# A change to a kernel

A Trainium2 kernel in raw Bass. Each change is traced through the code before it is run; then its result is given, and at the end why.

## The inputs

From the reference program:

~~~python
D_MODEL = 2048
BATCH = 1
SEQ = 256
DEPTH = 2
N_A = DEPTH // 2
N_B = DEPTH - N_A
A_QK_DIM = 128
A_V_DIM = 2 * A_QK_DIM
A_HEADS = D_MODEL // A_V_DIM
A_WIDTH = A_HEADS * A_V_DIM
B_HEAD_DIM = 128
B_HEADS = D_MODEL // B_HEAD_DIM
B_WIDTH = B_HEADS * B_HEAD_DIM
BLOCK = 128
NEG = -1e30
EPS = 1e-5
DN_ALPHA = (2.0 * DEPTH) ** 0.25
DN_BETA = (8.0 * DEPTH) ** -0.25
DEPTH_2 = 1
GRID_W = 64
CTX_LEN = 256
N_MIXERS = 2
S5_GROUP = 16
S5_GROUPS = D_MODEL // S5_GROUP
S5_STATE = 64
S5_DT_MIN = 0.001
S5_DT_MAX = 0.1
HG_HEADS = 16
HG_DK = D_MODEL // HG_HEADS
HG_DV = D_MODEL // HG_HEADS
HG_CHUNK = 32
MLP_HIDDEN = 4 * D_MODEL
NORM_EPS = 1e-6
_drawn_inputs = setup_inputs
def setup_inputs(seed=0):
    out = dict(first_inputs(seed))
    for name, value in second_inputs(seed + 1).items():
        if name != "x":
            out[name + "_2"] = value
    return out
def setup_inputs(seed=0):
    import zlib
    import numpy as np
    out = dict(_drawn_inputs(seed))
    spreads = {}
    factors = {'b_mod': 5.731,
     'a_lam_q1': 7.892,
     'a_lam_k1': 8.0,
     'a_lam_q2': 8.0,
     'a_lam_k2': 6.597,
     'a_subln_g': 25.873,
     'kv_b_mod': 8.0,
     'ctx_2': 83.456,
     'c_ctx_2': 158.848,
     'norm_mix_pre_2': 3.799,
     'norm_mix_post_2': 4.011,
     'norm_mlp_pre_2': 3.584,
     'norm_mlp_post_2': 4.133,
     's5_a_re_2': 200.0,
     's5_a_im_2': 3.732,
     's5_log_dt_2': 4.764,
     's5_b_re_2': 4.348,
     's5_b_im_2': 4.294,
     's5_c_re_2': 4.315,
     's5_c_im_2': 4.269}
    for name, (base, spread) in spreads.items():
        noise = np.random.default_rng([zlib.crc32(name.encode()), seed]).standard_normal(out[name].shape)
        drawn = base * np.exp(spread * noise) if base else spread * noise
        out[name] = __import__('jax').numpy.asarray(drawn.astype(out[name].dtype))
    for name, factor in factors.items():
        out[name] = (out[name] * factor).astype(out[name].dtype)
    return out
~~~

## The kernel

This version passes the check below. Parts that the changes do not touch are left out, as marked.

~~~python
import math
from contextlib import ExitStack
import concourse.bass as bass
from concourse import mybir
F32 = mybir.dt.float32
F32R = mybir.dt.float32r
ALU = mybir.AluOpType
ACT = mybir.ActivationFunctionType
AX = mybir.AxisListType.X
MUL, ADD, SUB, MAX, MIN = ALU.mult, ALU.add, ALU.subtract, ALU.max, ALU.min
D = 2048
KT = 16
# ... lines 13 to 21 left out
class Turns:
    def __init__(self):
        self.at, self.turn, self.had = {}, {}, {}
    def use(self, key, group, dmas=1):
        k = self.turn.get(group, 0)
        self.turn[group] = k + 1
# ... lines 28 to 32 left out
        self.sems, self.n, self.own = sems, {}, None
    def up(self, name):
        self.n[name] = self.n.get(name, 0) + 1
        self.own = (self.sems[name], self.n[name])
        return self.sems[name], 1
# ... lines 38 to 41 left out
MOD_END = {g: max(j for j, (h, _) in enumerate(MODS) if h == g) for g, _ in MODS}
MOD_FIRST = {g: min(j for j, (h, _) in enumerate(MODS) if h == g) for g, _ in MODS}
MOD_GROUPS = sorted(MOD_END, key=MOD_END.get)
MOD_OFF = {"m2": 0, "m2x": 96, "m0": 128, "kv": 176, "m1": 208}
MOD_OF = {"m0s": "m0", "m0g": "m0", "m2a": "m2", "m2b": "m2", "m2c": "m2", "m1s": "m1", "m1g": "m1", "kv": "kv"}
# ... lines 47 to 52 left out
N_PRE, NT, NG = 12, 5, 4
TILES_FIRST, TILES_B, TILE_M2A = 24, 36, 166
U_TILES = 8
G_TILES = {1 + 10 * p + s: (16 * (N_PRE + 1 + p) + 2 * s, 16 * (N_PRE + 1 + p) + 2 * s + 2) for p in range(3) for s in range(8)}
GATE_OUT = {9 + 10 * p: N_PRE + 1 + p for p in range(3)}
# ... lines 58 to 64 left out
def tiles_by(part):
    return TILES_B + -(-(16 * N_PRE - TILES_B) * part // 96)
KK_AFTER = [min(16 * N_PRE, tiles_by(6 * (ch + 1)) + 2) for ch in range(16)]
def mod_done(group):
    return MOD_GROUPS.index(group) + 1
def tables():
    ring, bank = Turns(), Turns()
# ... lines 72 to 82 left out
    def tile(i):
        pn, k = divmod(i, 16)
        if k == 0:
            for b in range(2):
                bank.use(("proj", pn, b), GD if pn < N_PRE else GL)
        if k % 4 == 0:
            ring.use(("proj", pn, k // 4), slots)
# ... lines 90 to 97 left out
    for i in range(16 * N_PRE):
# ... lines 99 to 108 left out
    bank.use(("fu",), GC)
    for i in range(U_TILES):
        tile(16 * N_PRE + i)
    bank.use(("ss", 0), GC)
    for pc in range(8):
        tile(16 * N_PRE + U_TILES + pc)
        bank.use(("u", 0, pc), GC)
# ... lines 116 to 165 left out
    for pc in range(8):
        bank.use(("u", 1, pc), GC)
# ... lines 168 to 184 left out
            for q in range(4):
                bank.use(("bc", "mlp" if n == NS - 3 else "mix", q), GC)
        if n == N_MLP - 1:
            for k in range(8):
                bank.use(("xt", "mlp", k), GA)
    return ring, bank
def build(nc, A, out):
    ctx = ExitStack()
    with ctx:
        ring_t, bank_t = tables()
        names = ["rows", "x", "ctx", "hc", "kk", "lam", "sub", "b", "c", "ar", "ai", "dt", "ms0", "ms1", "cl0", "cl1", "toep", "out", "bcg", "bcb",
# ... lines 196 to 202 stand in the diff
        S = {n: ctx.enter_context(nc.semaphore(n)) for n in names}
        LANDED = [ctx.enter_context(nc.semaphore(f"ring{i}_landed")) for i in range(NSLOT)]
        FILLED = [ctx.enter_context(nc.semaphore(f"bank{i}_filled")) for i in range(7)]
        EMPTIED = [ctx.enter_context(nc.semaphore(f"bank{i}_emptied")) for i in range(7)]
        def landed(*key):
            i, n = ring_t.at[key]
            return LANDED[i], 16 * n
        def filled(*key):
            i, n = bank_t.at[key]
            return FILLED[i], n
        def emptied(*key):
# ... lines 214 to 217 left out
        def bank(*key):
            return banks[bank_t.at[key][0]]
        sb = lambda name, n: ctx.enter_context(nc.sbuf_tensor(name, [128, n], F32))
        sbr = lambda name, n: ctx.enter_context(nc.sbuf_tensor(name, [128, n], F32R))
# ... lines 222 to 230 left out
        st = sb("st", 256)
        cpad = sb("cpad", 512)
        ROWS = sb("mod_rows", 512)
        first = ctx.enter_context(ExitStack())
# ... lines 235 to 239 left out
        BBD = sb1("BBD", 512)
# ... lines 241 to 254 left out
        banks = [ctx.enter_context(nc.psum_tensor(f"bank{i}", [128, 512], F32)) for i in range(8)]
# ... lines 256 to 307 left out
        def M(name, a, n=16):
            return MODC[:, MOD_OFF[name] + a:MOD_OFF[name] + a + n]
# ... lines 310 to 317 left out
        def mod_c(j):
            group = MODS[j][0]
            return slice(1, 3) if group == "m2a" else slice(1, 2) if MOD_OF[group] == "m2" else slice(0, 1)
# ... lines 321 to 340 left out
        bd = BBD[:, :].rearrange("p (d r m) -> p d r m", d=8, r=2)
        win = A["a_w_in"][0]
        GXB = [sm[:, 0:512], reg(R3 + 2560, 512)]
        def stage(pnl):
            i, before = pnl % 3, pnl // 3
            return sm[:, 512 + 512 * i:1024 + 512 * i], f"st{i}", before
        def proj_dst(pnl):
            which, loc = pnl // 8, pnl % 8
            if which < 2:
                return proj_d[which][:, 512 * loc:512 * loc + 512]
            return proj_d[which].rearrange("p (t n) -> p t n", t=2)[:, loc % 2, 512 * (loc // 2):512 * (loc // 2) + 512]
        distm = L1[:, 0:512].rearrange("p (t s) -> p t s", t=2)
        negm = L1[:, 512:1024].rearrange("p (t s) -> p t s", t=2)
# ... lines 354 to 360 stand in the diff
        vmats = [y.rearrange("p (d r m) -> p d r m", d=4, r=2) for y in vrows]
        bls = [(reg(R3, 512), reg(R3 + 512, 512)), (reg(R3 + 1024, 512), reg(R3 + 1536, 512))]
        bt = reg(R3 + 2048, 512)
        stA, stB = SF[:, 0:256], SF[:, 256:512]
        t_1, t_2 = sm[:, 512:768], sm[:, 768:1024]
        def half2(y):
            return y.rearrange("p (r d) -> p r d", r=2)
        xv = tok2(0)
        UL = LT[:, 0:4096].rearrange("p (g c) -> p g c", c=32)
# ... lines 370 to 376 stand in the diff
        to_chunk = sm[:, 1168:1424].rearrange("p (s a t c) -> p s a t c", s=2, a=4, t=2)
        of_row = sm[:, 1696:1704]
        y_mlp_rows = reg(4096, 2048)
        def row_of(run, q):
            return HC[:, q, :].rearrange("p (e g h) -> p e g h", e=2, h=16), HT[run][:, :, :, q, :]
        qT, kT = (kmaj(4096), kmaj(24576)), (kmaj(12288), kmaj(16384))
        vN, gN, oN = (tok2(8192), tok2(0)), (tok2(0), tok2(20480)), (tok2(24576), tok2(20480))
        h_raw = {"q": kmaj(24576), "k": kmaj(16384)}
        bcA, lnG, lnB = reg(24576, 2048), reg(26624, 2048), MSB[:, :]
        res_tmp = sm[:, 0:512]
        exb = [MSB[:, 0:512], MSB[:, 1024:1536]]
        wk = L2[:, 0:1536].rearrange("p (i x) -> p i x", i=3)
# ... lines 389 to 421 left out
        PW, PG = HL[:, 1152:1152 + 512 * NT], WHI[:, 0:512 * NG]
        yN = y_mlp[:, :].rearrange("p (t n) -> p t n", t=2)
        aN = N1[:, :].rearrange("p (t n) -> p t n", t=2)
        SQ = sm[:, 0:1024]
# ... lines 426 to 442 left out
        def tile_hi(i):
            at, n = (PW, NT) if i < 16 * N_PRE else (PG, NG)
# ... lines 445 to 456 left out
        part_no = {key: i + 1 for i, key in enumerate(part_of)}
# ... lines 458 to 470 left out
        def sync_program(sp):
# ... lines 472 to 489 left out
            def tile(i):
                if i % 4 == 0:
                    load(("proj", i // 16), win, 0, 512 * (i // 16), i % 16 // 4)
# ... lines 493 to 496 left out
            for pn in range(N_PRE):
# ... lines 498 to 500 left out
            load_w(("proj", N_PRE), win, 0, 512 * N_PRE)
# ... lines 502 to 511 left out
            sp.wait_ge(S["blm"], 32)
# ... lines 513 to 577 left out
        def gpsimd_program(g):
# ... lines 579 to 601 left out
            for r_, nm in enumerate(("re", "im")):
                by_pair(reg(R1 + 2048 * r_, 2048), A[f"s5_b_{nm}_2"][0].rearrange("d g p h -> d g (p h)"), "b")
            for r_, nm in enumerate(("re", "im")):
# ... lines 605 to 608 left out
            for i, n in enumerate(("a_lam_q1", "a_lam_k1", "a_lam_q2", "a_lam_k2")):
                g.dma_start(lamv[:, 128 * i:128 * i + 128], A[n].to_broadcast([128, 128])).then_inc(S["lam"], 16)
            sent = 1
            for ch in range(16):
# ... lines 613 to 615 left out
                for g2 in range(2):
                    for r_ in range(2):
                        g.tensor_copy(bd[64 * g2:64 * g2 + 64, :, r_, 16 * g2:16 * g2 + 16],
                                      Bb[64 * g2:64 * g2 + 64, r_, d0:d0 + 8, :]
                                      ).then_inc(*o.up("bd" if g2 and r_ else "pool"))
# ... lines 621 to 623 left out
                while sent < N_PRE and 16 * sent + 20 < tiles_by(6 * ch + 6):
# ... lines 625 to 627 left out
                g.wait_ge(S["clm"], ch + 1)
                g.dma_start(dst[:, :, 0, :], clrv[:, :, oo:oo + 128]).then_inc(S[f"cl{ch % 2}"], 16)
                g.dma_start(dst[:, :, 1, :], cliv[:, :, oo:oo + 128]).then_inc(S[f"cl{ch % 2}"], 16)
                if ch == 15:
                    rows = A["ctx_2"][0].rearrange("(c q) (a n) -> a c q n", q=8, a=4)
                    for a_ in range(4):
                        g.dma_start(HC[32 * a_:32 * a_ + 32], rows[a_]).then_inc(S["ctx"], 16)
            for pn in range(sent, N_PRE):
# ... lines 636 to 639 left out
            def masks():
                g.wait_ge(*filled("proj", 15, 1))
                for t2 in range(2):
# ... lines 643 to 653 left out
                    g.affine_select(out=tri[:, t2, :], in_=tri[:, t2, :], compare_op=ALU.is_ge, fill=0.0,
                                    base=-128 * t2, pattern=[[1, 256]], channel_multiplier=-1).then_inc(*o.up("mask"))
            for b in range(32):
                if b in (0, *GATE_OUT):
                    pn = GATE_OUT.get(b, N_PRE)
# ... lines 659 to 683 left out
            for t2 in range(2):
                g.wait_ge(S["ln"], 3 + t2)
                for a_ in range(4):
                    p0 = 32 * a_ + 16 * t2
                    g.dma_start(HC[p0:p0 + 16], xv[:, t2, 512 * a_:512 * a_ + 512]).then_inc(S["hc"], 16)
# ... lines 689 to 691 left out
        def scalar_program(a):
# ... lines 693 to 695 left out
            def copy(dst, src, *to):
                return a.copy(dst, src).then_inc(*(to or o.up("act")))
# ... lines 698 to 700 left out
            def own():
                a.wait_ge(*o.own)
            def rsqrt(dst, var, tmp, r):
                a.wait_ge(S["var"], r + 1)
                act(tmp, var, ACT.Ln)
                own()
                act(dst, tmp, ACT.Exp, *o.up("rs0"), scale=-0.5)
# ... lines 708 to 742 left out
            def finish(n):
# ... lines 744 to 746 left out
                if kind == "q":
                    for j, b in enumerate(bs_):
# ... lines 749 to 751 left out
                elif kind == "g":
                    for j, b in enumerate(bs_):
# ... lines 754 to 757 left out
                elif kind == "k":
                    for j, b in enumerate(bs_):
# ... lines 760 to 762 left out
                elif kind == "v":
                    if p == 0:
                        a.wait_ge(S["x_out"], 16)
                    for j, b in enumerate(bs_):
                        a.wait_ge(*filled("step", n, j))
                        copy(vN[1][:, j, cs], b, *empty("step", n, j))
                elif kind == "value":
                    for j, b in enumerate(bs_):
# ... lines 771 to 774 left out
                elif kind == "gate":
                    for j, b in enumerate(bs_):
# ... lines 777 to 780 left out
                elif kind == "out" and gr == 0:
                    for j, b in enumerate(bs_):
                        a.wait_ge(*filled("step", n, j))
                        copy(yN[:, j, cs], b, *empty("step", n, j))
                elif kind == "in":
                    i = 2 * (4 * gr + p)
                    for j, b in enumerate(bs_):
                        a.wait_ge(*filled("step", n, j))
                        if i:
                            a.wait_ge(S["hid"], i + j - 1)
                        act(SQ[:, 512 * j:512 * j + 512], b, ACT.Relu, *empty("step", n, j))
                    for j in range(2):
# ... lines 793 to 799 stand in the diff
            act(tc[:, 2:4], tc[:, 0:2], ACT.Exp, *o.up("dtexp"))
            def mod(j):
                a.wait_ge(*filled("mod", j))
                if j:
                    a.wait_ge(S["mod_sum"], j)
                copy(ROWS[:, :], bank("mod", j)[:, :], *empty("mod", j))
            for j in range(8):
                mod(j)
            def split_in(which, raw_, acol_, bcol_, n_scol, dst, first=8 * NS):
                for k2 in turned_in(which, raw_, acol_, bcol_, n_scol):
                    if k2 > 1:
                        a.wait_ge(*emptied("xt", which, k2 - 3))
# ... lines 812 to 818 left out
            split_in(0, x_raw, sc1, M("m0", 0), 1, PHk)
            def tile(i):
                if i % 4 == 0:
                    a.wait_ge(*landed("proj", i // 16, i % 16 // 4))
                if i == 16 * N_PRE:
                    a.wait_ge(S["clm"], 16)
                elif i >= 16 * N_PRE + NG:
                    a.wait_ge(*tile_done(i - NG))
                elif NT <= i < 16 * N_PRE:
                    a.wait_ge(*tile_done(i - NT))
                copy(tile_hi(i), tile_raw(i), *o.up("thi"))
# ... lines 830 to 834 left out
            def project(pnl):
# ... lines 836 to 840 left out
                if which == 3:
                    if pnl > 25:
                        a.wait_ge(*emptied("proj", (pnl - 2) // 2, pnl % 2))
                    act(GXB[pnl % 2], b[:, :], ACT.Sigmoid, *o.up("gsig"))
# ... lines 845 to 849 left out
                else:
                    copy(buf, b[:, :], *empty(*key))
            for i in range(16 * N_PRE + NT):
                if i < 16 * N_PRE:
                    tile(i)
                pn, k = divmod(i - NT, 16)
                if pn == 1 and k < 8:
                    state(2 * k)
                    state(2 * k + 1)
                if pn >= 0 and k == 15:
                    project(2 * pn)
                    project(2 * pn + 1)
# ... lines 862 to 868 stand in the diff
                a.wait_ge(S["rstd"], run + 1)
                for q in range(1, 8, 2):
                    src, dst = row_of(run, q)
                    for e in range(2):
                        act(dst[:, e], src[:, e], ACT.Copy, *o.up("turn_a" if e else "act"), scale=rsu[:, q:q + 1])
            for i in range(NG):
                tile(16 * N_PRE + i)
# ... lines 876 to 889 stand in the diff
            project(2 * N_PRE + 1)
            def v_out(key, dst, d0):
                n = dst.shape[-1]
                bv = bank(*key)[:, 0:64 * n].rearrange("p (d r c) -> p d r c", r=2, c=32)
                dv = dst if d0 < 64 else dst[:, ::-1]
                a.wait_ge(*filled(*key))
                for r_ in range(2):
                    copy(dv[:, :, r_, :].rearrange("p k d -> p d k"), bv[:, :, r_, :],
                         *(empty(*key) if r_ else o.up("act")))
            for b in range(33):
                if b in GATE_OUT:
                    project(2 * GATE_OUT[b])
                    project(2 * GATE_OUT[b] + 1)
                if 1 < b < 32:
                    a.wait_ge(S[f"ms{b % 2}"], 16 * (b // 2))
                    a.wait_ge(*filled("vc", b - 2))
                for r in range(2 if b < 32 else 0):
                    a.wait_ge(*filled("bl", b, r))
                    copy(vmats[b % 2][:, :, r, :], bank("bl", b, r)[:, :].rearrange("p (d m) -> p d m", d=4), *empty("bl", b, r))
                for i in range(*G_TILES.get(b + 1, (0, 0))):
                    tile(i)
                if b:
                    v_out(("vc", b - 1), Vc[:, :, :, 4 * b - 4:4 * b], 4 * b - 4)
                if b in MOD_AT_BL:
                    mod(MOD_AT_BL[b])
            for s in range(2):
                a.wait_ge(S[f"ms{s}"], 16 * 16)
            for t in range(20):
                if 0 <= t - 4 < 16:
                    i = t - 4
                    h, t2 = i // 2, i % 2
                    b = bank("ao", i)
                    a.wait_ge(*filled("ao", i))
                    copy(oN[0][:, t2, 256 * h:256 * h + 256], b[:, 0:256])
                    own()
                    act(MSB[:, 1792:2048], b[:, 0:256], ACT.Square, *empty("ao", i),
                        accum_out=ssq_a[:, 2 * h + t2:2 * h + t2 + 1])
                if 0 <= t - 1 < 16:
                    i = t - 1
# ... lines 929 to 931 left out
                        act(p[:, c, :], p[:, c, :], ACT.Exp, *o.up("aexp" if c else "act"), bias=s_[:, c:c + 1],
                            accum_out=s_[:, 2 + c:3 + c])
            rsqrt(st[:, 192:208], ssq_a, st[:, 224:240], 1)
            for h in range(4):
                w_hi(h)
            to_T(0)
            bcast("m0g", bcA)
            for n in range(N_W1):
                if n == N_Q:
                    rsqrt(st[:, 6:8], st[:, 4:6], st[:, 8:10], 2)
                    for j in MOD_AT_LN[0]:
                        mod(j)
                    split_in("q", h_raw["q"], sc1, M("m1", 0), 2, AHk, 8 * n)
                elif n == N_K:
                    a.wait_ge(*filled("step", N_K - 1, 1))
                    split_in("k", h_raw["k"], sc1, M("kv", 0), 3, AHk)
                    a.wait_ge(S["zt"], 1)
                    act(tz, tz, ACT.Exp)
                    own()
                    act(tz, tz, ACT.Ln, *o.up("zl"), bias=1.0)
                round_of(n, n in (N_Q - 1, N_W1 - 1))
                if n in MOD_AT_STEP:
                    mod(MOD_AT_STEP[n])
            for t in range(35):
                if 0 <= t - 2 < 32:
                    i = t - 2
                    w_ = 128 * (i % 2 + 1)
                    a.wait_ge(*filled("ft", i))
# ... lines 960 to 978 left out
            for t2 in range(2):
                a.wait_ge(S["ln"], 3 + t2)
                act(y_mlp_rows, xv[:, t2, :], ACT.Square, *o.up("sq" if t2 else "act"), accum_out=ss_lat[:, t2:t2 + 1])
# ... lines 982 to 984 left out
            turn(1)
# ... lines 986 to 1037 left out
                    a.wait_ge(S["gx"], q + 1)
                    act(e_, e_, ACT.Sigmoid, *o.up("gs"), scale=2.0 * GELU_C)
                    a.wait_ge(S["gz"], q + 1)
                    in_hi(HHk, zT, q)
                if t < 4:
                    if t == 0:
                        a.wait_ge(*emptied("z", 6))
                    own()
                    act(reg(8192 + 1024 * t, 1024), reg(4096 + 1024 * t, 1024), ACT.Square, *o.up("gq"))
            for n in range(N_GLU, N_MLP):
                round_of(n)
                if n == N_GLU + 2:
                    bcast("mix", row_mix)
                if n % 2 == 0 and n > N_GLU:
                    squares((n - N_GLU) // 2 - 1)
            squares(3)
            rsqrt(st[:, 0:2], st[:, 2:4], st[:, 4:6], 5)
            for t2 in range(2):
                a.wait_ge(S["xres"], t2 + 1)
                own()
                act(junk_mix, xv[:, t2, :], ACT.Square, *o.up("xsq"), accum_out=st[:, 2 + t2:3 + t2])
            rsqrt(st[:, 0:1], st[:, 2:3], st[:, 4:5], 6)
            rsqrt(st[:, 1:2], st[:, 3:4], st[:, 5:6], 7)
            a.wait_ge(S["xn"], 1)
            split_in("mlp", raw, pcol, M("m2", 48), 4, HHk)
            for n in range(N_MLP, NS):
                round_of(n)
                if n in MOD_AT_STEP:
                    mod(MOD_AT_STEP[n])
                if n == NS - 3:
# ... lines 1068 to 1073 left out
        def vector_program(v):
            o = Order(S)
            def tt(dst, x, y, op, *to):
                return v.tensor_tensor(dst, x, y, op).then_inc(*(to or o.up("dve")))
            def ts(dst, x, s1, s2, o1, o2, *to):
                if s2 is None:
                    return v.tensor_scalar(dst, x, s1, None, o1).then_inc(*(to or o.up("dve")))
                return v.tensor_scalar(dst, x, s1, s2, o1, o2).then_inc(*(to or o.up("dve")))
# ... lines 1082 to 1084 left out
            def copy(dst, src, *to):
                return v.tensor_copy(dst, src).then_inc(*(to or o.up("dve")))
# ... lines 1087 to 1091 left out
            def own():
                v.wait_ge(*o.own)
            def newton(dst, var, tmp, r, *to):
                v.wait_ge(S["rs0"], r + 1)
                tt(tmp, dst, dst, MUL)
                own()
                tt(tmp, tmp, var, MUL)
                own()
                ts(tmp, tmp, -0.5, 1.5, MUL, ADD)
                own()
                tt(dst, dst, tmp, MUL, *to)
            def turned_in(which, dst, acol_, bcol_):
                for k2 in range(0, 8, 2):
# ... lines 1105 to 1107 left out
                    for j in range(2):
                        k = 2 * k2 + j
                        ts(dst[:, k, :], bank("xt", which, k2)[:, 256 * j:256 * j + 256], acol_[:, k:k + 1], bcol_[:, k:k + 1],
# ... lines 1111 to 1144 left out
            def finish(n):
# ... lines 1146 to 1148 left out
                if kind in ("wout0", "wout1"):
                    for j, b in enumerate(bs_):
# ... lines 1151 to 1156 left out
                        v.bn_stats(bs[:, j, p, :], xv[:, j, cs]).then_inc(*o.up("dve"))
                elif kind == "g":
                    for j, b in enumerate(bs_):
# ... lines 1160 to 1166 left out
                elif kind == "out" and gr:
                    for j, b in enumerate(bs_):
# ... lines 1169 to 1173 left out
                elif kind == "in":
                    i = 2 * (4 * gr + p)
                    for j in range(2):
                        sq = SQ[:, 512 * j:512 * j + 512]
                        v.wait_ge(*emptied("step", n, j))
                        tt(sq, sq, sq, MUL, *o.up("relu2"))
# ... lines 1180 to 1198 left out
            def project(pnl):
# ... lines 1200 to 1204 left out
                v.wait_ge(S["gsig"], pnl - 23)
# ... lines 1206 to 1215 left out
            ts(ctmp, C("c", 0, 48), -80.0, None, MAX, None, *o.up("cin"))
            v.wait_ge(S["cexp"], 1)
            ts(ctmp, ctmp, 1.0, None, ADD, None)
# ... lines 1219 to 1227 left out
            def discretise():
# ... lines 1229 to 1232 left out
                for g in range(2):
                    h = slice(g * 64, g * 64 + 64)
                    ts(zr[:, h], are[:, h], tc[:, 2 + g:3 + g], sc0, MUL, MUL)
                    ts(zi[:, h], aim[:, h], tc[:, 2 + g:3 + g], sc0, MUL, MUL)
                own()
                ts(wr, zr, 1.0 / 6, 1.0, MUL, ADD)
                ts(wi, zi, 1.0 / 6, None, MUL, None)
                for n in (5, 4, 3, 2):
# ... lines 1241 to 1252 left out
                    ts(wr, ta, 1.0 / n, 1.0, MUL, ADD)
                    ts(wi, tb, 1.0 / n, None, MUL, None)
# ... lines 1255 to 1268 left out
                for _ in range(DOUBLINGS):
# ... lines 1270 to 1277 left out
                    ts(wi, wi, 2.0, None, MUL, None)
# ... lines 1279 to 1301 left out
                ts(lbr, wr, 1.0, None, ADD, None)
# ... lines 1303 to 1312 left out
                for tau in range(9):
                    for r_, cur in enumerate((curr, curi)):
# ... lines 1315 to 1321 left out
                    if tau == 8:
                        copy(LR8[:, 0:128], curr)
                        copy(LR8[:, 128:256], curr)
                        ts(LS8[:, 0:128], curi, -1.0, None, MUL, None)
# ... lines 1326 to 1340 left out
            for _ in discretise():
                pass
            mod_bias("m0s")
            own()
            ts(sc1, M("m0", 16), 1.0, None, ADD, None, *o.up("scol"))
            split_in(0, x_raw, sc1, M("m0", 0), PHk, PLk, "pre")
            split = {"n": 0}
            def tiles(n):
                for i in range(split["n"], n):
                    v.wait_ge(S["thi"], i + 1)
                    tt(tile_lo(i), tile_raw(i), tile_hi(i), SUB, *o.up("tlo"))
                    if i == TILE_M2A:
# ... lines 1353 to 1358 stand in the diff
                return x.unsqueeze(2).to_broadcast([128, 128, 16])
            tiles(TILES_FIRST)
            v.wait_ge(*emptied("st", "b", 7))
            own()
            tt(tmpb, bT[:, 1], bcw(tci), MUL)
            tiles(TILES_FIRST + 2)
            v.wait_ge(*filled("st", "c", 7))
            tt(Bb[:, 0], bT[:, 0], bcw(tcr), MUL)
            tiles(TILES_FIRST + 4)
            own()
            tt(Bb[:, 0], Bb[:, 0], tmpb, SUB)
            tiles(TILES_FIRST + 6)
            own()
            tt(tmpb, bT[:, 0], bcw(tci), MUL)
            tiles(TILES_FIRST + 8)
            tt(Bb[:, 1], bT[:, 1], bcw(tcr), MUL)
            tiles(TILES_FIRST + 10)
            own()
            tt(Bb[:, 1], Bb[:, 1], tmpb, ADD, *o.up("Bbar"))
            tiles(TILES_B)
            v.wait_ge(S["sub"], 16)
            ts(SUBG[:, :], SUBG[:, :], 1.0 - LAM_INIT, None, MUL, None)
# ... lines 1381 to 1422 left out
            for ch in range(16):
# ... lines 1424 to 1426 left out
                for part in cmul(cT[:, 0], cT[:, 1], L1v, 8, 9, 8 * ch, *cl_bufs[ch % 2], ct, True, "clm"):
                    tiles(tiles_by(6 * ch + part))
# ... lines 1429 to 1435 left out
            v.reduce_sum(ls[:, 1:2], lamv[:, 256:384], AX).then_inc(*o.up("lamx"))
            v.wait_ge(S["lame"], 1)
            tt(nlam, ls[:, 3:4], ls[:, 2:3], SUB)
            own()
            ts(nlam, nlam, -LAM_INIT, None, ADD, None)
# ... lines 1441 to 1443 left out
            def u_piece(run, pc):
                gs = slice(16 * pc, 16 * pc + 16)
                v.wait_ge(*filled("u", run, pc))
                y = u_of[run][:, gs, :]
                tt(y, bank("u", run, pc)[:, :].rearrange("p (g c) -> p g c", g=16), by_group(run, 0, gs), MUL, *empty("u", run, pc))
                own()
                tt(y, y, by_group(run, 1, gs), ADD, *o.up("u_made"))
            def u_norm(run):
                v.wait_ge(*filled("ss", run))
                copy(varu, bank("ss", run)[:, 0:8], *empty("ss", run))
                own()
                ts(varu, varu, 1.0 / D, 1e-6, MUL, ADD, *o.up("var"))
                newton(rsu, varu, tmpu, (0, 4)[run], *o.up("rstd"))
            def turn(run):
                v.wait_ge(S["rstd"], run + 1)
                for q in range(0, 8, 2):
                    src, dst = row_of(run, q)
                    for e in range(2):
                        ts(dst[:, e], src[:, e], rsu[:, q:q + 1], None, MUL, None, *o.up("turn_v" if e else "dve"))
            copy(spread, ident[:, :].rearrange("p (b h) -> p b h", h=16).unsqueeze(2).to_broadcast([128, 8, 8, 16]), *o.up("fu"))
            tiles(16 * N_PRE + U_TILES)
# ... lines 1465 to 1479 stand in the diff
            def bl(b):
                if b > 1:
                    v.wait_ge(*filled("bl", b - 2, 1))
                for _ in cmul(Bb[:, 0], Bb[:, 1], L2v, 4, 8, 4 * b, *bls[b % 2], bt, False, "blm"):
                    pass
            bl(0)
            bl(1)
            tiles(G_TILES[1][1])
            for b in range(1, 32):
                if b in GATE_OUT:
                    project(2 * GATE_OUT[b])
# ... lines 1491 to 1493 left out
                if b + 1 in G_TILES:
                    tiles(G_TILES[b + 1][1])
# ... lines 1496 to 1516 left out
            v.wait_ge(S["mask"], 2)
            for t in range(20):
# ... lines 1519 to 1525 left out
                if 0 <= t - 2 < 16:
# ... lines 1527 to 1532 left out
                    ts(p[:, 0, :], p[:, 0, :], s_[:, 4:5], None, MUL, None)
# ... lines 1534 to 1550 left out
            ts(ssq_a, ssq_a, 1.0 / 256, 1e-5, MUL, ADD, *o.up("var"))
# ... lines 1552 to 1563 left out
            def layer_norm(l):
                mv = st[:, 0:4].rearrange("p (t s) -> p t s", t=2)
                own()
                for t2 in range(2):
                    v.bn_aggr(mv[:, t2, :], bs[:, t2, :, :].rearrange("p c s -> p (c s)")).then_inc(*o.up("dve"))
                own()
                ts(st[:, 4:6], mv[:, :, 1], 1e-5, None, ADD, None, *o.up("var"))
# ... lines 1571 to 1582 left out
            for n in range(N_W1):
                if n == N_Q:
# ... lines 1585 to 1587 left out
                    ts(sc1, M("m1", 16), 1.0, None, ADD, None, *o.up("scol"))
                    split_in("q", h_raw["q"], sc1, M("m1", 0), AHk, ALk, N_Q, 8 * n)
                    scan_ctx(2)
                elif n == N_K:
# ... lines 1592 to 1594 left out
                    ts(sc1, M("kv", 16), 1.0, None, ADD, None, *o.up("scol"))
                    split_in("k", h_raw["k"], sc1, M("kv", 0), AHk, ALk, N_K)
# ... lines 1597 to 1601 left out
                    ts(tz, zz, -1.0, None, MUL, None)
                    own()
                    tt(tz, tz, zz, MIN, *o.up("zt"))
                    ts(lf, zz, 0.0, None, MIN, None)
# ... lines 1606 to 1614 left out
            ts(nFT[0:16, :], bank("nFT")[0:16, 0:256], -1.0, None, MUL, None, *empty("nFT"))
# ... lines 1616 to 1655 left out
            v.wait_ge(S["sq"], 2)
            for t2 in range(2):
                ts(ss_rows[:, t2, :], of_row, ss_lat[:, t2:t2 + 1], None, MUL, None, *o.up("ss_rows"))
            u_norm(1)
            v.wait_ge(S["hc"], 16 * 8)
            turn(1)
            for pc in range(8):
                u_piece(1, pc)
# ... lines 1664 to 1693 left out
            for t in range(6):
# ... lines 1695 to 1701 left out
                if t < 4:
                    z, e_ = reg(4096 + 1024 * t, 1024), reg(8192 + 1024 * t, 1024)
                    v.wait_ge(S["gq"], t + 1)
                    ts(e_, e_, 0.044715, 1.0, MUL, ADD)
# ... lines 1706 to 1709 left out
            tt(pcol, M("m2", 32), C("npost"), MUL, *o.up("pcol"))
# ... lines 1711 to 1723 left out
            ts(st[:, 2:4], st[:, 2:4], 1.0 / D, 1e-6, MUL, ADD, *o.up("var"))
# ... lines 1725 to 1730 left out
            for t2 in range(2):
                v.wait_ge(S["xsq"], t2 + 1)
                ts(st[:, 2 + t2:3 + t2], st[:, 2 + t2:3 + t2], 1.0 / D, 1e-6, MUL, ADD, *o.up("var"))
                newton(st[:, t2:t2 + 1], st[:, 2 + t2:3 + t2], st[:, 4 + t2:5 + t2], 6 + t2)
                own()
                ts(yN[:, t2, :], xv[:, t2, :], st[:, t2:t2 + 1], None, MUL, None, *o.up("xn" if t2 else "dve"))
            stt(pcol, M("m2", 64), 1.0, C("mpre"), ADD, MUL, *o.up("scol"))
            split_in("mlp", raw, pcol, M("m2", 48), HHk, HLk, N_MLP)
            for n in range(N_MLP, NS):
                round_of(n)
                if n == max(MOD_AT_STEP) + 1:
                    mod_bias("m2c")
                    own()
                    tt(pcol2, M("m2", 80), C("mpost"), MUL, *o.up("pcol"))
            row = row_mlp
            for t2 in range(2):
                v.wait_ge(S["xsq"], 3 + t2)
                ts(st[:, 2 + t2:3 + t2], st[:, 2 + t2:3 + t2], 1.0 / D, 1e-6, MUL, ADD, *o.up("var"))
# ... lines 1749 to 1753 left out
        def tensor_program(p):
            def mm(dst, l_, r_, start, stop):
                return p.matmul(dst, l_, r_, start=start, stop=stop, skip_group_check=True)
# ... lines 1757 to 1764 left out
            def sums(j):
# ... lines 1766 to 1771 left out
                for i in range(4):
                    c0 = 256 + 2 * (nt + i) if group == "m2a" else mod_base(j) + i
                    t = mm(MB0[:, c0:c0 + c_.stop - c_.start], ROWS[:, 128 * i:128 * i + 128], sel[:, c_], True, True)
                t.then_inc(S["mod_sum"], 1)
            def mod(j):
                if j and j - 1 not in [MOD_END[g_] for g_ in SUMMED]:
                    sums(j - 1)
                for q in range(4):
# ... lines 1780 to 1783 left out
                    for i in range(4):
                        t = mm(bank("mod", j)[32 * i:32 * i + 32, :], cwide[:, 4 * q + i, :], w[:, i, :], q == 0, q == 3)
# ... lines 1786 to 1806 left out
            def bcast(which, colap):
                for q in range(4):
                    room("bc", which, q)
                    for j in range(4):
                        k = 4 * q + j
                        t = mm(bank("bc", which, q)[:, 128 * j:128 * j + 128],
                               colap[:, k:k + 1].to_broadcast([128, 128]), ident[:, :], True, True)
                    t.then_inc(*fill("bc", which, q))
            def multiply(n):
# ... lines 1816 to 1819 left out
                for r in range(8):
# ... lines 1821 to 1829 left out
                    if kind in TURNED:
                        for cb in range(4):
                            blk = slice(128 * cb, 128 * cb + 128)
                            dst = step_banks(n)[cb // 2][:, 256 * (cb % 2):256 * (cb % 2) + 256]
                            for s in range(2):
                                k = 2 * r + s
                                for m, (wx, ax) in enumerate(((w_hi, a_hi), (w_hi, a_lo), (w_lo, a_hi))):
                                    t = mm(dst, wx[:, s, blk], ax[:, k, :], k == 0 and m == 0 and cb % 2 == 0, k == KT - 1 and m == 2)
                            if r == 7 and cb % 2:
                                t.then_inc(*fill("step", n, cb // 2))
                    else:
                        for j in range(2):
                            blk = slice(128 * j, 128 * j + 128)
                            for s in range(2):
                                k = 2 * r + s
                                for m, (wx, ax) in enumerate(((w_hi, a_hi), (w_lo, a_hi), (w_hi, a_lo))):
                                    t = mm(step_banks(n)[j], ax[:, k, blk], wx[:, s, :], k == 0 and m == 0, k == KT - 1 and m == 2)
# ... lines 1847 to 1850 left out
            def pre_tile(i):
# ... lines 1852 to 1857 left out
                p.wait_ge(S["tlo"], i + 1)
                w_hi, w_lo = tile_hi(i), tile_lo(i)
                for b in range(2):
                    if pn < 8:
                        for cb in (2 * b, 2 * b + 1):
                            blk = slice(128 * cb, 128 * cb + 128)
                            dst = bank("proj", pn, b)[:, 256 * (cb % 2):256 * (cb % 2) + 256]
                            for m, (wx, ax) in enumerate(((w_hi, PHk), (w_hi, PLk), (w_lo, PHk))):
                                t = mm(dst, wx[:, blk], ax[:, k, :], k == 0 and m == 0 and cb % 2 == 0, k == KT - 1 and m == 2)
                    else:
                        blk = slice(128 * b, 128 * b + 128)
                        for m, (wx, ax) in enumerate(((w_hi, PHk), (w_lo, PHk), (w_hi, PLk))):
                            t = mm(bank("proj", pn, b)[:, :], ax[:, k, blk], wx, k == 0 and m == 0, k == KT - 1 and m == 2)
# ... lines 1871 to 1881 left out
            for j in range(8):
# ... lines 1883 to 1886 left out
                if j == 4:
                    p.wait_ge(S["lam_cols"], 1)
                    room("lam")
                    for i, s_ in enumerate((cr, ci, lbr, lbi)):
# ... lines 1891 to 1894 left out
            def state(i):
# ... lines 1896 to 1899 left out
                for j in range(4):
                    h = 4 * h4 + j
                    for g2 in range(2):
                        src = craw[:, r_, g2, h, :] if i >= 8 else braw[:, r_, g2, :, h]
                        t = mm(bank("st", w, i % 8)[64 * g2:64 * g2 + 64, 128 * j:128 * j + 128], src, ident[:, :], True, True)
                t.then_inc(*fill("st", w, i % 8))
            def corners(ch):
# ... lines 1907 to 1909 left out
                p.wait_ge(S["bd"], ch + 1)
                p.wait_ge(S["clm"], ch + 1)
                bv = bank("kk", ch)[:, 0:256].rearrange("p (a x) -> p a x", a=2)
                for i in range(8):
                    dst = bv[32 * (i % 4):32 * (i % 4) + 32, i // 4, :]
                    mm(dst, bd[:, i, 0, :], clrv[:, i, ko:ko + 128], True, False)
                    t = mm(dst, bd[:, i, 1, :], cliv[:, i, ko:ko + 128], False, True)
                t.then_inc(*fill("kk", ch))
            for pn in range(N_PRE):
# ... lines 1919 to 1928 left out
            def u_turn(run, pc):
                a_, e = pc // 2, pc % 2
                at = slice(32 * a_, 32 * a_ + 32)
                if pc == 0:
                    p.wait_ge(S["turn_v"], 4 * (run + 1))
                    p.wait_ge(S["turn_a"], 4 * (run + 1))
                room("u", run, pc)
                for j in range(16):
                    t = p.transpose(bank("u", run, pc)[:, 32 * j:32 * j + 32], HT[run][at, e, j, :, :].rearrange("p q h -> p (q h)"),
                                    ident[at, at])
                t.then_inc(*fill("u", run, pc))
            def u_sums(run):
# ... lines 1941 to 1946 stand in the diff
                    for t2 in range(2):
                        t = mm(bank("ss", 1)[:, 0:8], to_chunk[:, t2].rearrange("p a t c -> p (a t c)"), ss_rows[:, t2, :],
                               t2 == 0, t2 == 1)
                    t.then_inc(*fill("ss", 1))
# ... lines 1951 to 1964 stand in the diff
            def v_chunk(key, mv, Uv, d0):
                n = mv.shape[1]
                bv = bank(*key)[:, 0:64 * n].rearrange("p (d r c) -> p d r c", r=2, c=32)
                room(*key)
                for dd in range(n):
                    gp = (d0 + dd) % 64
                    for r_ in range(2):
                        for g2 in range(2):
                            t = mm(bv[64 * g2:64 * g2 + 64, dd, r_, :], mv[:, dd, r_, 64 * g2:64 * g2 + 64],
                                   Uv[:, gp + 64 * g2, :], True, True)
                t.then_inc(*fill(*key))
            for b in range(33):
                if b < 32:
                    p.wait_ge(S["blm"], b + 1)
# ... lines 1979 to 1985 left out
                if b:
                    p.wait_ge(*emptied("bl", b - 1, 1))
                    if b == 1:
                        p.wait_ge(S["u_made"], 8)
# ... lines 1990 to 1994 left out
            for t_ in range(20):
                if 0 <= t_ - 4 < 16:
# ... lines 1997 to 2002 left out
                    for s in range(t2 + 1):
                        t = mm(bank("ao", i)[:, 0:256], a_av(i)[:, 128 * s:128 * s + 128], vN[0][:, s, 256 * h:256 * h + 256],
# ... lines 2005 to 2013 left out
                if t_ < 16:
# ... lines 2015 to 2017 left out
                    for c in range(2):
                        t = mm(bank("as", t_)[:, 256 * c:256 * c + w_], qT[0][:, 2 * h + c, 128 * t2:128 * t2 + 128],
# ... lines 2020 to 2023 left out
            bcast("m0g", M("m0", 32))
            for n in range(N_W1):
# ... lines 2026 to 2030 left out
                elif n == N_K:
# ... lines 2032 to 2036 left out
                    for t2 in range(2):
                        for k in range(KT):
                            t = mm(bank("zf")[:, 16 * t2:16 * t2 + 16], h_raw["k"][:, k, 128 * t2:128 * t2 + 128], zw[:, k, :],
# ... lines 2040 to 2046 left out
            for s in range(2):
                t = mm(bank("nFT")[0:16, 0:256], lf[:, s, :], tri[:, s, :], s == 0, s == 1)
            t.then_inc(*fill("nFT"))
            room("FN")
            for t2 in range(2):
                for s in range(t2 + 1):
                    t = mm(bank("FN")[:, 16 * t2:16 * t2 + 16], tri[:, s, 128 * t2:128 * t2 + 128], lf[:, s, :], s == 0, s == t2)
            t.then_inc(*fill("FN"))
            p.wait_ge(*emptied("FN"))
            for t_ in range(35):
                if 0 <= t_ - 3 < 32:
# ... lines 2058 to 2061 left out
                    for s in range(t2 + 1):
                        t = mm(bank("fo", i)[:, 0:128], a_av(i)[:, 128 * s:128 * s + 128], vN[1][:, s, 128 * h:128 * h + 128],
# ... lines 2064 to 2072 left out
                if t_ < 32:
# ... lines 2074 to 2079 left out
                    mm(b[:, 0:w_], qT[1][:, h, 128 * t2:128 * t2 + 128], kT[1][:, h, 0:w_], True, False)
                    mm(b[:, 0:w_], ident[0:16, h:h + 1].to_broadcast([16, 128]), nFT[0:16, 0:w_], False, True
# ... lines 2082 to 2086 left out
            bcast("m1g", M("m1", 32))
# ... lines 2088 to 2092 left out
            u_sums(1)
            for pc in range(8):
                u_turn(1, pc)
            p.wait_ge(S["u_made"], 16)
# ... lines 2097 to 2102 left out
            for f in range(2):
                p.wait_ge(S["copied"], 32 * (f + 1))
                for i in range(8):
# ... lines 2106 to 2113 left out
                    for j in range(4):
                        gg = 4 * g4 + j
                        gp = 4 * (8 * f + i) + j
                        for d_ in range(2):
                            for r_ in range(2):
                                mm(b[0:64, 128 * j:128 * j + 128], SbD[:, r_, 64 * d_ + gp, :, :].rearrange("p g c -> p (g c)"),
                                   cl[:, d_, j, r_, :], d_ == 0 and r_ == 0, False)
                        for g2 in range(2):
                            t = mm(b[32 * g2:32 * g2 + 32, 128 * j:128 * j + 128], UL[:, gp + 64 * g2, :], wt[:, 2 * gg + g2, :],
# ... lines 2123 to 2147 left out
        block = ctx.enter_context(nc.Block())
# ... lines 2149 to 2182 left out
~~~

## The check

Each version is built for the chip and then run in the instruction-level simulator with its race detector on. The run must end, and the outputs must be finite and agree with the reference within bounds. A version can fail by a data race, a semaphore race, a deadlock, NaN or inf, wrong values, a read of memory that it has not written, or a refusal by the build. The simulator fills memory that was never written with NaN and refuses most reads of bytes that still belong to an earlier tile.

## Change 1, to the kernel above

~~~diff
--- before.py
+++ after.py
@@ -196,7 +196,7 @@
                  "zf", "x_out", "x_back", "st0", "st1", "st2", "p0", "p1", "p2", "p3", "x1",
                  "dve", "act", "pool",
                  "ident", "cin", "cexp", "cact", "dtexp", "lam_cols", "scol", "mod_sum", "mod_bias", "Bbar", "taken", "half",
-                 "tile", "thi", "tlo", "gsig", "bd", "clm", "mask", "lamx", "lame", "acol", "sq", "var", "rs0", "rstd", "u_made", "fu", "ss_rows", "turn_v", "turn_a", "blm",
+                 "tile", "thi", "tlo", "gsig", "bd", "clm", "mask", "lamx", "lame", "acol", "sq", "sq_even", "var", "rs0", "rstd", "u_made", "fu", "ss_rows", "turn_v", "turn_a", "blm",
                  "amax", "aexp", "amix", "on", "res", "ln", "gsil", "zt", "zl", "lf", "fmax", "fexp", "step", "copied",
                  "zeroed", "gq", "gx", "gs", "gz", "oth", "hhi", "hlo", "whi", "wlo", "gated", "gsq", "relu2", "hidhi", "hid",
                  "pcol", "xn", "xres", "xsq"]
@@ -354,7 +354,6 @@
         tri = L1[:, 1024:1536].rearrange("p (t s) -> p t s", t=2)
         ls = st[:, 100:104]
         nlam = st[:, 104:105]
-        acol, acol2 = st[:, 64:80], st[:, 80:96]
         U = reg(R1, 4096).rearrange("p (g c) -> p g c", c=32)
         Vc = reg(R5, 8192).rearrange("p (k r d) -> p k r d", k=32, r=2)
         vrows = [MSB[:, 0:1024], MSB[:, 1024:2048]]
@@ -370,7 +369,9 @@
         HC = reg(R6, 4096).rearrange("p (q n) -> p q n", q=8)
         HT = [reg(off, 4096).rearrange("p (e g q h) -> p e g q h", e=2, g=16, q=8) for off in (R3, 24576)]
         u_of, FU, FU_made = (U, UL), (reg(R5 + 3712, 256), LT[:, 4096:4352]), L1[:, 2048:2304]
-        u_cols = (acol, M("m2x", 0), acol2, M("m2", 0))
+        u_cols = st[:, 128:192]
+        acol, u_shift, acol2, u_shift2 = (st[:, 128 + 16 * i:144 + 16 * i] for i in range(4))
+        ssq6, ssmv = st[:, 208:232].rearrange("p (q s) -> p q s", q=4), st[:, 232:240].rearrange("p (q s) -> p q s", q=4)
         spread = MSB[:, 1024:2048].rearrange("p (b q h) -> p b q h", b=8, q=8)
         ssu, varu, rsu, tmpu = (st[:, 16 + 8 * i:24 + 8 * i] for i in range(4))
         ss_lat, ss_rows = st[:, 48:50], sm[:, 1152:1168].rearrange("p (t q) -> p t q", t=2)
@@ -793,7 +794,9 @@
                         a.wait_ge(S["relu2"], i + j + 1)
                         copy(DHk[:, 4 * p + 2 * j:4 * p + 2 * j + 2, :],
                              SQ[:, 512 * j:512 * j + 512].rearrange("p (k n) -> p k n", k=2), *o.up("hidhi"))
+            logs = "natural_log_exp_and_others"
             a.dma_start(x0, A["x"][0].rearrange("(t p) n -> p t n", p=128)).then_inc(S["x"], 16)
+            a.preload_act_table_set(logs)
             a.wait_ge(S["cin"], 1)
             act(ctmp, ctmp, ACT.Exp, *o.up("cexp"), scale=-1.0)
             a.wait_ge(S["dt"], 64)
@@ -862,7 +865,7 @@
                     if pn in MOD_AT_PRE:
                         mod(MOD_AT_PRE[pn])
             def square(q):
-                if q:
+                if q > 1:
                     own()
                 act(MSB[:, 0:512], HC[:, q, :], ACT.Square, *o.up("sq" if q == 7 else "act"), accum_out=ssu[:, q:q + 1])
             def turn(run):
@@ -876,14 +879,17 @@
             a.wait_ge(S["lamx"], 1)
             act(ls[:, 2:4], ls[:, 0:2], ACT.Exp, *o.up("lame"))
             a.wait_ge(S["ctx"], 16 * 4)
-            for q in range(8):
+            for q in range(1, 8, 2):
                 square(q)
-                tile(16 * N_PRE + NG + q)
+            tile(16 * N_PRE + NG)
+            tile(16 * N_PRE + NG + 1)
             rsqrt(rsu, varu, tmpu, 0)
+            for i in range(NG + 2, U_TILES + 1):
+                tile(16 * N_PRE + i)
             for s in range(2):
                 a.wait_ge(S[f"cl{s}"], 16 * 16)
             turn(0)
-            for i in range(NG + 8, 16):
+            for i in range(U_TILES + 1, 16):
                 tile(16 * N_PRE + i)
             project(2 * N_PRE)
             a.wait_ge(*filled("u", 0, 7))
@@ -1353,6 +1359,8 @@
                         mod_bias("m2a")
                         own()
                         stt(acol, M("m2x", 16), 1.0, C("npre"), ADD, MUL)
+                        copy(u_shift, M("m2x", 0))
+                        copy(u_shift2, M("m2", 0))
                         stt(acol2, M("m2", 16), 1.0, C("npre"), ADD, MUL, *o.up("acol"))
                 split["n"] = n
             def bcw(x):
@@ -1465,15 +1473,30 @@
             v.wait_ge(*filled("fu"))
             for i in range(4):
                 copy((FU[0], FU_made)[i // 2][:, 128 * (i % 2):128 * (i % 2) + 128].rearrange("p (k b) -> p b k", b=8),
-                     bank("fu")[:, 128 * i:128 * i + 128].rearrange("p (b k) -> p b k", b=8),
+                     bank("fu")[:, :].rearrange("p (b i k) -> p i b k", b=8, i=4)[:, i],
                      *(empty("fu") if i == 3 else o.up("dve")))
+            v.wait_ge(S["ctx"], 16 * 4)
+            for q in range(4):
+                v.bn_stats(ssq6[:, q, :], HC[:, 2 * q, :]).then_inc(*o.up("dve"))
+            tiles(16 * N_PRE + NG + 1)
+            for q in range(4):
+                v.bn_aggr(ssmv[:, q, :], ssq6[:, q, :]).then_inc(*o.up("dve"))
+            own()
+            even = ssu.rearrange("p (q e) -> p q e", e=2)[:, :, 0]
+            tt(even, ssmv[:, :, 0], ssmv[:, :, 0], MUL)
+            own()
+            tt(even, even, ssmv[:, :, 1], ADD)
+            own()
+            ts(even, even, 512.0, None, MUL, None, *o.up("sq_even"))
+            tiles(16 * N_PRE + NG + 2)
             u_norm(0)
+            tiles(16 * N_PRE + U_TILES + 1)
             for s in range(2):
                 v.wait_ge(S[f"cl{s}"], 16 * 16)
+            turn(0)
             v.wait_ge(S["kk"], 16)
-            turn(0)
             for pc in range(8):
-                tiles(16 * N_PRE + U_TILES + pc + 1)
+                tiles(16 * N_PRE + U_TILES + min(pc + 3, 8))
                 u_piece(0, pc)
             project(2 * N_PRE)
             project(2 * N_PRE + 1)
@@ -1941,6 +1964,7 @@
                 room("ss", run)
                 if run == 0:
                     p.wait_ge(S["sq"], 1)
+                    p.wait_ge(S["sq_even"], 1)
                     mm(bank("ss", 0)[:, 0:8], sel[:, :], ssu, True, True).then_inc(*fill("ss", 0))
                 else:
                     p.wait_ge(S["ss_rows"], 2)
@@ -1951,14 +1975,13 @@
             p.wait_ge(S["acol"], 1)
             p.wait_ge(S["fu"], 1)
             room("fu")
-            for i, x in enumerate(u_cols):
-                for b in range(8):
-                    t = mm(bank("fu")[:, 128 * i + 16 * b:128 * i + 16 * b + 16], spread[:, b, :, :].rearrange("p q h -> p (q h)"), x,
-                           True, True)
+            for b in range(8):
+                t = mm(bank("fu")[:, 64 * b:64 * b + 64], spread[:, b, :, :].rearrange("p q h -> p (q h)"), u_cols, True, True)
             t.then_inc(*fill("fu"))
             for i in range(U_TILES):
                 pre_tile(16 * N_PRE + i)
-            u_sums(0)
+                if i == NG - 1:
+                    u_sums(0)
             for pc in range(8):
                 pre_tile(16 * N_PRE + U_TILES + pc)
                 u_turn(0, pc)
~~~

### Trace

1. Hunks in order.
- H1: adds semaphore `sq_even`.
- H2: removes `acol, acol2` at `st[:, 64:96]`.
- H3: `u_cols = st[:, 128:192]`, holding `acol`, `u_shift`, `acol2`, `u_shift2`, 16 columns each; `ssq6` = `st[:, 208:232]` as [4, 6]; `ssmv` = `st[:, 232:240]` as [4, 2].
- H4: `a.preload_act_table_set(logs)` after the `x` DMA.
- H5: `square` waits `own()` only for `q > 1`.
- H6: ScalarE squares q = 1, 3, 5, 7 only; tiles reordered around `rsqrt` and `turn(0)`.
- H7: VectorE copies `M("m2x", 0)` and `M("m2", 0)` into `st`.
- H8: new view of `bank("fu")`; `bn_stats`, `bn_aggr`, three ops on `even`; changed `tiles` bounds; `kk` wait moved after `turn(0)`.
- H9: TensorE waits `sq_even`.
- H10: 8 matmuls of 64 columns; `u_sums(0)` moved to after `pre_tile(195)`.

2. H2, H3, H7: who writes `st[:, 128:192]`? In `tiles`, at i = 166, after `mod_bias("m2a")` and `own()`: `stt(acol)`, both copies, then `stt(acol2)` with `o.up("acol")`. All four read `MODC` behind that `own()` and write disjoint columns 128-144, 144-160, 160-176, 176-192. TensorE reads after `p.wait_ge(S["acol"], 1)`, carried by the last of the four on VectorE's FIFO queue. The passing code covered `acol` by the same increment on `acol2`; the copies fall between those two. Other users of `st[:, 128:192]` would be in lines left out. `ssq6` and `ssmv` overlap `st[:, 224:240]`, the temporary of `rsqrt(st[:, 192:208], ssq_a, st[:, 224:240], 1)`, which waits `var` ≥ 2, raised by VectorE long after the `even` ops. That closes it.

3. H10 and H8, layout of `bank("fu")`. Matmul b writes columns 64b to 64b+64, last 448-512, one bank; column = 64b + 16i + k. The reader's `"p (b i k) -> p i b k"` with b=8, i=4 gives k = 16 and the same index. Each matmul has start and stop set, so nothing accumulates. Data and view agree.

4. H4. The name matches a set in the Trainium skill, "ScalarE: Activation LUTs", which holds exp and ln, and the compiler inserts loads where others are needed. About `preload_act_table_set` itself the Trainium skill does not say; no finding rests on it.

5. H5, H6: the squares. All write `MSB[:, 0:512]`. q = 1 has no `own()`, as q = 0 had none before; q = 3, 5, 7 wait on the previous square. `sq` rises once, at q = 7, so the later wait for `sq` ≥ 2 still counts correctly. ScalarE writes odd columns of `ssu`, VectorE even columns: disjoint 4-byte elements. The sum of squares over 512 values is 512·(mean² + var), which is what `even` computes.

6. Deadlock test, with 16·N_PRE = 192, NG = 4, U_TILES = 8. ScalarE order: tiles 192-195, squares, 196, 197, `rsqrt` (waits `var` ≥ 1), 198-200, `turn(0)`, 201-207. From i = 196 on, `tile(i)` needs `tile_done(i - 4)`. TensorE order: `pre_tile` 192-195, `u_sums(0)` (needs `sq`, `sq_even`), 196-199. VectorE must raise `sq_even` and `var` without needing `thi` for tile 198 or later.

7. The VectorE line just before H8 is printed at the end of line 1464: `tiles(16 * N_PRE + U_TILES)`, that is `tiles(200)`. It is outside the diff's hunks: H8 starts at line 1465 with `v.wait_ge(*filled("fu"))`, and the diff shows it neither removed nor altered. It runs i up to 199, each with `v.wait_ge(S["thi"], i + 1)`, so it needs `thi` ≥ 200, which means ScalarE has done tile 199.

8. In the passing code this was met: ScalarE did tiles 196-203 between squares, before `rsqrt`, and TensorE did `pre_tile` 192-199 before `u_sums(0)`. After the change:
- VectorE in `tiles(200)`: i = 192-197 pass, provided ScalarE does 196 (needs `tile_done(192)`) and 197 (needs `tile_done(193)`); TensorE supplies those after `acol`, `fu` and `tlo`. At i = 198 it waits `thi` ≥ 199.
- ScalarE after tile 197 enters `rsqrt(rsu, varu, tmpu, 0)`: `a.wait_ge(S["var"], 1)`. `thi` stands at 198.
- `var` is first raised in `u_norm(0)`, `ts(varu, ...) o.up("var")`, on VectorE after `tiles(200)`.
- TensorE after `pre_tile(195)` stops in `u_sums(0)` at `p.wait_ge(S["sq_even"], 1)`, also raised on VectorE after `tiles(200)`.
ScalarE waits on VectorE and VectorE waits on ScalarE. Does an earlier increment of `var` free it? The wait value `r + 1` = 1 with r = 0 and `newton(..., (0, 4)[run])` mark `u_norm(0)` as the first raiser. The cycle is closed on every schedule.

9. A second sign of mismatch: were `tiles(200)` to finish, `tiles(197)` would loop over an empty range and set `split["n"] = 197`; `tiles(198)` would then redo tile 197 and raise `tlo` twice for it. The new bounds 197, 198, 201 presume an earlier bound of at most 196. That code is never reached.

10. `bn_stats` to `bn_aggr`: `bn_aggr` reads `ssq6` that `bn_stats` wrote, with only `tiles(197)` between and no `own()`. The Trainium skill, "VectorE: DVE Perf Modes", warns that a same-engine read-after-write needs a semaphore. With `split["n"]` = 200 nothing stands between them, a race. It lies behind the blocked wait of step 8 and does not execute.

11. What executes before the stall? The new copies, the `fu` matmuls, the four squares and tiles to 197. The squares formerly had `tile(196 + q)` between them; square 0 ran with no prior tile wait, so square 1 has the same predecessors: `ctx` ≥ 64 and tiles 192-195. `HC` is read after `a.wait_ge(S["ctx"], 64)`. No race is visible among these.

12. Remaining places. `turn(0)` ahead of the `kk` wait writes `HT[0]` in R3; whether the `kk` DMAs touch R3 is in lines left out. The loop bounds `200 + min(pc + 3, 8)` run 203 at pc = 0, 207 at pc = 4, 208 from pc = 5; ScalarE's tiles 201-207 need `tile_done` 197-203, which TensorE gives ahead of each `u_turn`. These lie past the stall as well.

13. Weighing. First and certain on the printed lines: the cycle between `tiles(200)` on VectorE and `rsqrt`'s wait on `var` on ScalarE, with TensorE held on `sq_even`. The `bn_aggr` race and the repeated `tlo` increments come later in VectorE's program and are not reached. A refusal of the preload call or of the `bn_stats` shapes would come earlier but nothing printed shows one. The run is expected to hang.

Verdict before the run: it deadlocks (chance of passing: 4 in 100).

### Result

The version deadlocked.

~~~text
DeadlockException: Deadlock detected!
simulate(): machine quiescent with 56 timeline(s) still parked — deadlock:
  core 0 I-13442: parked on SemWait { wait: SyncWait { sync_type: semaphore, id: 157, ant_name: Some("sq_even"), wait_mode: sem_ge_imm, wait_value: Some(1), wait_reg: None }, receive_overhead_ns: 29 }
  core 0 I-13461
~~~

## Trying a fix

Steps 7 and 8 found this: the message, cut after I-13461, shows a wait for `sq_even` of 1, TensorE's in `u_sums(0)`. `tiles(16 * N_PRE + U_TILES)` must stop at NG, the last tile before the squares. Step 10's missing `own()` is mended too.

~~~diff
--- before.py
+++ after.py
@@ -1470,5 +1470,5 @@
                         ts(dst[:, e], src[:, e], rsu[:, q:q + 1], None, MUL, None, *o.up("turn_v" if e else "dve"))
             copy(spread, ident[:, :].rearrange("p (b h) -> p b h", h=16).unsqueeze(2).to_broadcast([128, 8, 8, 16]), *o.up("fu"))
-            tiles(16 * N_PRE + U_TILES)
+            tiles(16 * N_PRE + NG)
             v.wait_ge(*filled("fu"))
             for i in range(4):
@@ -1480,4 +1480,5 @@
                 v.bn_stats(ssq6[:, q, :], HC[:, 2 * q, :]).then_inc(*o.up("dve"))
             tiles(16 * N_PRE + NG + 1)
+            own()
             for q in range(4):
                 v.bn_aggr(ssmv[:, q, :], ssq6[:, q, :]).then_inc(*o.up("dve"))
~~~

`tiles` now stops at 196, then 197, 198, 201 and 203 to 208, so no tile repeats. Tiles 196 and 197 need only TensorE's 192 and 193, before `u_sums(0)`; `sq_even` and `var` then rise without `thi` above 198. `own()` orders `bn_aggr` after the statistics. Remaining risks are the interleaved columns of `ssu` and left-out users of `st[:, 128:192]` or R3, which the hang may have hidden. They weigh moderately. Chance of passing: 82 in 100.

The patched version passed the check.

The pass confirms that the cycle is gone and that the new order ran clean in the simulator; the patched version was not run on a chip. The patch cures the fault and gives up the `tlo` work on tiles 196 to 199 ahead of the `fu` copies. No run tested `own()` alone. "must stop at NG, the last tile before the squares" is inexact: the bound 196 makes tile 195 the last, and a bound of 197 would also repeat no tile and need no `thi` above 197. "need only TensorE's 192 and 193" is false: tile 196 also waits for `landed("proj", i // 16, i % 16 // 4)`.

## Why change 1 failed

The rule comes from the code: each engine runs its program in order, and a wait blocks until its count is raised. Before the change, ScalarE copied tiles 196-203 between the squares, ahead of `rsqrt`, and TensorE ran `pre_tile` 192-199 before `u_sums(0)`, so `tiles(200)` was safe. A chip would hang too; the Trainium skill, "Debugging Trainium Hangs", lists unsatisfiable semaphore waits as a cause.

The trace in hindsight. Steps 7 and 8 decided it, and both hold. Step 10 is wrong to say that nothing stands between `bn_stats` and `bn_aggr`: no wait does, but three other VectorE instructions lie between each write of `ssq6[:, q, :]` and its read, and the page that step cites says one intervening instruction removed the stale read on trn2. Step 9 is wrong that the new bounds presume an earlier bound of at most 196: with 197, `tiles(197)` would run over an empty range and leave `split["n"]` at 197, so no tile would repeat. The repeated tiles of step 9 and the missing wait of step 10 are absent from the patched version: the bound becomes 196 and `own()` precedes `bn_aggr`; neither was reached in the failing one. The pass settles the doubts of steps 4 and 13: the build accepts `preload_act_table_set` and the `bn_stats` shapes. Steps 2 and 12 rested on left-out lines (other users of `st[:, 128:192]`, the `kk` DMAs against `turn(0)`); the patched version keeps both and ran clean in the simulator, which settles nothing about the chip.

To carry over. When a change moves producer steps (here ScalarE's `tile` copies) to after a cross-engine wait, recount the waits, changed or not, that come before the raise of that semaphore, on the raising engine and on every engine it depends on: none may need a step that the producer takes only after its own wait.
